# A change to a kernel

A Trainium2 kernel in raw Bass. Each change is traced through the code before it is run; then its result is given, and at the end why.

## The inputs

From the reference program:

~~~python
D_MODEL = 1024
BATCH = 1
SEQ = 256
DEPTH = 2
PLE_DIM = 256
N_EVEN = (DEPTH + 1) // 2
N_ODD = DEPTH // 2
SSD_HEADS = 16
SSD_HEAD_DIM = 64
SSD_INNER = SSD_HEADS * SSD_HEAD_DIM
SSD_GROUPS = 2
SSD_HPG = SSD_HEADS // SSD_GROUPS
SSD_STATE = 128
SSD_CONV = 4
SSD_CHUNK = 128
SSD_XBC = SSD_INNER + 2 * SSD_GROUPS * SSD_STATE
SC_DIM = 1024
SC_CONV = 3
MIX_IN = SSD_INNER + SSD_XBC + SSD_HEADS + 3 * SC_DIM
MIX_OUT = SSD_INNER + SC_DIM
ATTN_HEADS = 16
ATTN_KV_HEADS = 4
ATTN_GROUP = ATTN_HEADS // ATTN_KV_HEADS
ATTN_HEAD_DIM = 64
WINDOW = 128
ATTN_BLOCK = 128
QKV_DIM = (ATTN_HEADS + 2 * ATTN_KV_HEADS) * ATTN_HEAD_DIM
D_FF = ((8 * D_MODEL + 3 * 256 - 1) // (3 * 256)) * 256
ALPHA = (2 * DEPTH) ** 0.25
BETA = (8 * DEPTH) ** -0.25
LN_EPS = 1e-5
RMS_EPS = 1e-5
DEPTH_2 = 1
CHUNK = 64
D_MIX = D_MODEL
HEAD_DIM = 64
D_RWKV = D_MIX // 2
D_SB = D_MIX - D_RWKV
H_RWKV = D_RWKV // HEAD_DIM
H_SB = D_SB // HEAD_DIM
DECAY_LORA = 64
ICLR_LORA = 64
VRES_LORA = 32
def setup_inputs(seed=0):
    out = dict(first_inputs(seed))
    for name, value in second_inputs(seed + 1).items():
        if name != "x":
            out[name + "_2"] = value
    for name, value in third_inputs(seed + 2).items():
        if name != "x":
            out[name + "_3"] = value
    return out
def setup_inputs(seed=0):
    import zlib
    import numpy as np
    out = dict(_drawn_inputs(seed))
    spreads = {}
    factors = {'ssd_conv_b': 6.449,
     'ssd_d': 3.119,
     'ssd_norm_w': 8.0,
     'b_qkv': 5.614,
     'attn_sinks': 8.0,
     'b_o': 3.273,
     'b_ple_gate': 6.59,
     'norm1_g_2': 5.566,
     'norm2_g_2': 18.833,
     'decay_up_2': 4.528,
     'iclr_a0_2': 7.187,
     'k_k_2': 53.048,
     'k_a_2': 3.154,
     'lnx_w_2': 64.0,
     'lnx_b_2': 64.0,
     'q_norm_g_2': 33.081,
     'k_norm_g_2': 45.304,
     'sb_out_g_2': 54.048,
     'router_b_2': 53.896,
     'exp_b1_2': 41.088,
     'exp_b2_2': 64.0,
     'b_ada_3': 4.96,
     'g_pre_3': 3.423,
     'g_post_3': 37.76,
     'g_q_lat_3': 24.439,
     'g_kv_lat_3': 16.622,
     'b_merge_3': 64.0}
    for name, (base, spread) in spreads.items():
        noise = np.random.default_rng([zlib.crc32(name.encode()), seed]).standard_normal(out[name].shape)
        drawn = base * np.exp(spread * noise) if base else spread * noise
        out[name] = jnp.asarray(drawn.astype(out[name].dtype))
    for name, factor in factors.items():
        out[name] = (out[name] * factor).astype(out[name].dtype)
    return out
~~~

## The kernel

This version passes the check below. Parts that the changes do not touch are left out, as marked.

~~~python
import numpy as np
from contextlib import ExitStack
import concourse.bass as bass
from concourse import mybir
F32 = mybir.dt.float32
I32 = mybir.dt.int32
BF16 = mybir.dt.bfloat16
U32 = mybir.dt.uint32
ALU = mybir.AluOpType
ACT = mybir.ActivationFunctionType
AX = mybir.AxisListType.X
P = 128
TOK = 256
NB = TOK // P
D = 1024
DT = D // P
DEPTH = 2
PANEL = 256
# ... lines 19 to 29 left out
HD = 64
# ... lines 31 to 36 left out
RMS_EPS = 1e-6
# ... lines 38 to 55 left out
    at, out = 0, {}
# ... lines 57 to 75 left out
        half = width // 2
# ... lines 77 to 93 left out
    return np.concatenate([np.asarray(m[n], np.float32).reshape(P, w) for n, w in MATRICES], axis=1)
# ... lines 95 to 109 left out
class Signal:
    def __init__(self, sem):
        self.sem, self.base, self.raised = sem, 0, 0
    def at(self, n):
        return self.base + n
# ... lines 115 to 119 left out
    def close(self, n):
        self.base += n
class Core:
    def __init__(self, nc, a, ctx):
# ... lines 124 to 130 left out
        self.ps = ctx.enter_context(nc.psum_tensor("ps", [P, 8, 512], F32))
        self.panel_loaded = [self.counter(f"panel_loaded{s}") for s in range(RING)]
        self.panel_used = self.counter("panel_used")
        self.first_done = self.counter("first_tile_done")
        self.act_evac = self.counter("act_evac")
        self.dve_evac = self.counter("dve_evac")
        self.const_loaded = self.counter("const_loaded")
        self.chain = {e: self.counter(f"{e}_chain") for e in ("pe", "act", "dve", "pool")}
        self.sem_a, self.sem_b, self.sem_c, self.sem_d, self.sem_e = (
            self.counter(n) for n in ("stage_in", "stage_mid", "stage_exp", "stage_mul", "stage_out"))
        self.sem_f, self.sem_g, self.sem_h = self.counter("stage_aux"), self.counter("stage_aux2"), self.counter("stage_end")
        self.shared = [self.counter(f"layer_signal{i}") for i in range(64)]
        self.junk = self.sb("junk", [P, 1])
        self.rstd, self.gain = self.sb("norm_rstd", [P, TOK]), self.sb("norm_gain", [P, DT])
# ... lines 145 to 150 left out
    def sb(self, name, shape, dt=F32):
        return self.ctx.enter_context(self.nc.sbuf_tensor(name, shape, dt))
# ... lines 153 to 155 left out
        at, n = self.v_at[name]
        return self.vec[0:parts, at + i:at + i + 1]
    def vs(self, name):
        at, n = self.v_at[name]
        return self.vec[:, at:at + n]
    def m(self, name, i=0, w=None):
        at, n = self.m_at[name]
        w = w or min(n, P)
        return self.mat[:, at + i * w:at + i * w + w]
    def load_table(self, act, func):
        act.activation(self.junk[:, :], self.v("junk"), func)
    def block(self):
        return self.nc.Block(no_gpsimd_drain=True)
    def link(self, which, eng):
        sig = self.chain[which]
        def link(ins):
            sig.base += 1
            ins.then_inc(sig.sem, 1)
            eng.wait_ge(sig.sem, sig.base)
        return link
def next_panel(core, pe):
    i = core.turn
    slot = core.slot_of(i)
# ... lines 179 to 181 left out
def issue_panels(core, sp, upto):
    while core.issued < min(upto, len(core.stream)):
        i = core.issued
        name, j, k0, kn = core.stream[i]
        slot = core.slot_of(i)
# ... lines 187 to 191 left out
class NormTail:
    def __init__(self, core, out, src, gain, shift):
        self.core, self.out, self.src, self.gain, self.shift_of = core, out, src, gain, shift
        self.scaled, self.ready = core.sem_g, core.sem_h
    def sums(self, pe):
# ... lines 197 to 199 left out
    def root(self, dve):
        pass
    def scale(self, dve):
# ... lines 203 to 205 left out
    def shift(self, act):
# ... lines 207 to 209 left out
    def wait(self, pe, k):
        pe.wait_ge(self.ready.sem, self.ready.at(k + 1))
    def close(self):
        self.scaled.close(DT)
        self.ready.close(DT)
# ... lines 215 to 223 left out
class Woven:
    def __init__(self, programs):
        self.waiting = [[program, 0] for program in programs]
        self.slot = 0
# ... lines 228 to 233 left out
        while any(entry[1] is not None for entry in self.waiting):
            self.advance()
class Weave:
    def __init__(self, pe=(), act=(), dve=(), pool=()):
# ... lines 238 to 244 stand in the diff
    sources, hooks = {p[0]: p[1] for p in parts}, {p[0]: p[2] for p in parts if len(p) > 2}
    mine = []
    i = core.used
    while i < len(core.stream) and (core.stream[i][0] in sources or core.stream[i][0].startswith("ada")):
# ... lines 249 to 252 left out
    kt = {n: max([core.stream[i][2] + core.stream[i][3] for i in own if core.stream[i][0] == n]) for n in sources}
# ... lines 254 to 267 left out
    bank_of, reused, user = {}, {}, {}
# ... lines 269 to 276 left out
    core.wait_tile = wait_tile
    def wait_product(eng, i):
        n = unit_of[last_panel[i // 2]]
        if i % 2 == 0:
            eng.wait_ge(core.first_done.sem, core.first_done.at(n + 1))
        else:
            eng.wait_ge(core.panel_used.sem, core.panel_used.at(last_panel[i // 2] + 1))
    core.wait_product = wait_product
    core.bank_of_tile = lambda i: bank_of[unit_of[last_panel[i // 2]], i % 2]
    def wait_bank(pe, n, c):
        if reused[n, c] is not None:
            n, c = reused[n, c]
            q, i = units[n]
            if fast[q]:
                pe.wait_ge(seven.combined.sem, seven.combined.at(fast_panels.index(i) + 1))
            else:
                wait_tile(pe, 2 * q + c)
    with core.block() as block:
# ... lines 295 to 300 left out
        def _(pe):
# ... lines 302 to 304 left out
            for i in own:
                panel, j, k0, kn = core.stream[i]
                turn, w = next_panel(core, pe)
                assert turn == i, (turn, i)
                last = k0 + kn == kt[panel]
# ... lines 310 to 312 left out
                if fast[q]:
                    half, f = kn // 2, fast_panels.index(i)
                    for product in seven.ORDER:
# ... lines 316 to 319 left out
                        seven.wait(pe, product, f, panel, j, k0)
# ... lines 321 to 343 left out
                for c in range(0 if fast[q] or both else 2):
# ... lines 345 to 347 left out
                    if raw is not None and t < raw.COUNT:
                        for m, k in enumerate(raw.ORDER):
                            raw.before(pe, t, m)
                            mm = pe.matmul(core.ps[:, bank_of[n, c], 0:raw.WIDTH], w[:, k * PANEL + c * P:k * PANEL + c * P + P], raw.moving(k),
                                           start=(m == 0), stop=(m == DT - 1))
                    for k in range(kn if raw is None or t >= raw.COUNT else 0):
                        if raw is not None and t == raw.COUNT:
                            raw.wait(pe, k)
                        if source is not None and i == mine[0] and c == 0:
# ... lines 357 to 364 stand in the diff
                        mm.then_inc(core.first_done.sem, 1)
                    if last:
                        woven.advance()
            woven.rest()
            assert core.turn > mine[-1]
        def evacuations(eng, which):
# ... lines 371 to 374 left out
            for i, (e, take, after) in enumerate(tiles):
                q, c = i // 2, i % 2
                n = unit_of[last_panel[q]]
                if fast[q] and c == 0:
                    for panel in [panel for panel in own if pair_of[panel] == q]:
# ... lines 380 to 390 left out
                        eng.wait_ge(core.panel_used.sem, core.panel_used.at(panel + 1))
# ... lines 392 to 394 left out
                if e == which:
                    if fast[q]:
                        f = fast_panels.index(last_panel[q])
                        eng.wait_ge(seven.combined.sem, seven.combined.at(f + 1))
                        part = seven.tile(f, c)
                    else:
                        wait_product(eng, i)
                        part = core.ps[:, bank_of[n, c], 0:TOK]
                    take(eng, part).then_inc(evac[which].sem, 1)
# ... lines 404 to 438 left out
    core.used = mine[-1] + 1
# ... lines 440 to 446 left out
class SevenProducts:
# ... lines 448 to 453 left out
    def __init__(self, core, s, parts, signals):
        def sb(name, shape):
            return s.enter_context(core.nc.sbuf_tensor("seven_" + name, shape, F32))
        self.core, self.names, self.groups = core, tuple(parts), {}
        self.first_pair, self.moving_of, self.keepers = {}, {}, {}
        self.only = {}
# ... lines 460 to 466 left out
        self.stage, self.part = sb("stage", [P, 2, 2 * TOK]), sb("part", [P, 3 * P])
        self.second = sb("second", [P, P])
        self.summed, self.turned, self.copied, self.combined = signals
# ... lines 470 to 473 left out
    def wait(self, pe, product, f, name, j, k0):
        if product in self.SUMMED:
            pe.wait_ge(self.summed.sem, self.summed.at(4 * f + self.SUMMED[product]))
        if product in self.TURNED and j == self.first_pair[name]:
            pe.wait_ge(self.turned.sem, self.turned.at(4 * self.groups[name, k0] + self.TURNED[product]))
# ... lines 479 to 482 left out
        at = tile[0] * PANEL + tile[1] * P
# ... lines 484 to 489 left out
    def sums(self, pool, f, i, fast_panels):
        core, summed = self.core, self.summed
        slot, kn = core.slot_of(i), core.stream[i][3]
# ... lines 493 to 520 left out
    def combine_first(self, dve, link, n, one):
        part = self.part
# ... lines 523 to 529 left out
    def keep(self, dve, link, n, panel):
        name, j, k0, _ = panel
        dve.wait_ge(self.combined.sem, self.combined.at(n + 1))
        link(self.keepers[name](dve, j, k0, self.stage[:, n % 2, :].rearrange("p (t n) -> p t n", n=TOK)))
    def close(self, panels):
        self.summed.close(4 * panels)
        self.turned.close(4 * len(self.groups))
        self.copied.close(panels)
        self.combined.close(panels)
# ... lines 539 to 542 left out
        slot = 0
# ... lines 544 to 547 left out
def bcast(ap, shape):
    return ap.to_broadcast(shape)
def copy_tiles(core, dst, eng="act", func=None, bias=None, scale=1.0):
    def take(m):
        if eng == "dve":
            return lambda e, ps: e.tensor_copy(dst(m), ps)
        if bias is None:
            return lambda e, ps: e.activation(dst(m), ps, func or ACT.Copy, scale=scale)
        return lambda e, ps: e.activation(dst(m), ps, func or ACT.Identity, bias=bias(m), scale=scale)
    return take
class Loaded:
    def __init__(self, sig):
        self.sig = sig
    def wait(self, pe, k):
        if k == 0:
            pe.wait_ge(self.sig.sem, self.sig.at(16))
    def sums(self, pe):
# ... lines 565 to 567 left out
    def shift(self, act):
        pass
    def root(self, dve):
        pass
    def scale(self, dve):
        pass
    def close(self):
        pass
class RmsNorm(NormTail):
    def __init__(self, core, out, g, scale, shift):
        gs = core.gain
        super().__init__(core, out, core.x, lambda k: gs[:, k:k + 1], lambda k: shift[:, k:k + 1])
        self.g, self.one_less = g, scale
        self.squared, self.var, self.rooted, self.summed, self.inverse = core.sem_a, core.sem_b, core.sem_c, core.sem_d, core.sem_e
    def sums(self, pe):
        core = self.core
# ... lines 584 to 588 left out
        core = self.core
# ... lines 590 to 595 left out
        core = self.core
# ... lines 597 to 602 left out
    def close(self):
        super().close()
        self.squared.close(DT)
        for sig in (self.var, self.rooted, self.summed, self.inverse):
            sig.close(1)
def ssd_layer(core, run, s):
    nc, ps = core.nc, core.ps
    ident = core.m("ident")
    def sb(name, shape):
        return s.enter_context(nc.sbuf_tensor(name, shape, F32))
# ... lines 613 to 618 left out
    parts, part_of = (s.enter_context(nc.sbuf_tensor(name, [3 * 32, w], BF16)) for name, w in (("acs_parts", TOK), ("acs_select", 32)))
# ... lines 620 to 622 left out
    xd, sq, rstd = xbc, z, seg
# ... lines 624 to 630 left out
    def conv(link, dve, dst, src, w, n, bias=None):
# ... lines 632 to 639 left out
    tiles = []
    for t in range(XBC_T):
        def take(e, p_, t=t):
            if t >= 2:
                e.wait_ge(conv_done.sem, conv_done.at(t - 1))
            return e.activation(xbp[:, t % 2, 4:4 + TOK], p_, ACT.Copy)
# ... lines 646 to 651 left out
        def take(e, p_, t=t):
            e.wait_ge(core.act_evac.sem, core.act_evac.at(C0 + t + 1))
            return e.tensor_tensor(scp[:, t, 4:4 + TOK], scp[:, t, 4:4 + TOK], p_, ALU.mult)
        def after(e, link, wait_tile, t=t):
# ... lines 656 to 659 left out
        def take(e, p_, t=t):
            return e.tensor_tensor(y_sc[:, t, :], y_sc[:, t, :], p_, ALU.mult)
# ... lines 662 to 684 left out
        link = core.link("act", act)
# ... lines 686 to 706 left out
        link(dve.scalar_tensor_tensor(out=dt[:, :], in0=dt[:, :], scalar=0.0, in1=ab[:, :], op0=ALU.max, op1=ALU.add))
        link(dve.tensor_scalar(ab[:, :], dt[:, :], acc[:, 0:1], -1.0, ALU.mult, ALU.mult))
        for c in range(NB):
            link(dve.tensor_tensor_scan(acs[:, c * P:c * P + P], core.m("ones")[0:16, :],
                                        ab[:, c * P:c * P + P], 0.0, ALU.mult, ALU.add))
# ... lines 712 to 743 left out
        for n, src in enumerate([dt[:, 0:P], dt[:, P:2 * P], acs[:, 0:P], acs[:, P:2 * P], dte[:, :]]):
# ... lines 745 to 789 left out
        for part in range(3):
# ... lines 791 to 825 left out
        link = core.link("dve", dve)
# ... lines 827 to 918 left out
    def close():
        for sig, n in ((acs_split, 1), (x_loaded, 16), (dtw_loaded, 16), (vec_loaded, 16), (mat_loaded, 16), (core.sem_e, 1)):
            sig.close(n)
        for sig, n in zip(core.shared, (1, 1, 1, XBC_T, 3, 1, 1, NB, NB, 1, 1, 1, 1, 1, *(SSD_HEADS,) * 5, DT, DT, DT, 1, 1, 1, DT, 1, 1)):
            sig.close(n)
# ... lines 924 to 927 left out
    def __init__(self, core, run, n, g, b, first, alpha, split, fill, kept=()):
        self.core, self.run, self.n, self.first, self.alpha, self.fill = core, run, n, first, alpha, fill
# ... lines 930 to 932 left out
        self.sem = dict(zip(names, (*core.shared[28:40], *core.shared[61:63])))
# ... lines 934 to 937 left out
    def wait(self, eng, name, i):
        sig = self.sem[name]
        before = self.added_before if name == "x_added_up" else self.n * self.each[name]
        eng.wait_ge(sig.sem, sig.at(before + i))
    def inc(self, name):
        return self.sem[name].sem, 1
# ... lines 944 to 946 left out
        def take(e, p):
            x = self.core.x[:, m, :]
            if m < 6 and self.alpha != 1.0 and not self.split and m // 2 not in self.kept:
                return e.scalar_tensor_tensor(out=x, in0=x, scalar=self.alpha, in1=p, op0=ALU.mult, op1=ALU.add)
            return e.tensor_tensor(x, x, p, ALU.add)
# ... lines 952 to 958 left out
        core, ps, x, sq, ones = self.core, self.core.ps, self.core.x, self.run.sq, self.core.m("ones")
# ... lines 960 to 992 left out
        core, x, sq = self.core, self.core.x, self.run.sq
# ... lines 994 to 1008 left out
        core, x, run = self.core, self.core.x, self.run
# ... lines 1010 to 1016 left out
        core, ps, x, run, rstd = self.core, self.core.ps, self.core.x, self.run, self.core.rstd
        link = core.link("dve", dve)
        def across(t, n):
            return bcast(t[:, :].unsqueeze(1), [P, n, TOK])
        summed = 4 if self.split else 5
# ... lines 1022 to 1036 left out
        link(dve.scalar_tensor_tensor(out=late, in0=late, scalar=self.alpha, in1=across(run.shift, 2), op0=ALU.mult, op1=ALU.add))
# ... lines 1038 to 1048 left out
        link(dve.scalar_tensor_tensor(out=run.shift[:, :], in0=run.offset[:, :], scalar=-1.0, in1=run.offset[:, :], op0=ALU.mult,
                                      op1=ALU.mult))
# ... lines 1051 to 1055 left out
            dve.tensor_tensor(part, part, across(run.offset, 4), ALU.add).then_inc(*self.inc("moved"))
# ... lines 1057 to 1067 left out
    def __init__(self, core, run, first):
        self.core, self.run, self.first = core, run, first
        self.squared, self.var, self.rooted, self.summed, self.inverse = core.sem_a, core.sem_b, core.sem_c, core.sem_d, core.sem_e
    def tensor(self, pe):
        core = self.core
# ... lines 1073 to 1087 left out
        core = self.core
# ... lines 1089 to 1095 left out
    def close(self):
        self.squared.close(DT)
        for sig in (self.var, self.rooted, self.summed, self.inverse):
            sig.close(1)
ADA_BANK = 3
class Modulations:
    def __init__(self, core, run):
        self.core, self.run = core, run
        self.rows_ready, self.folded = core.shared[40:42]
        self.last = {name: max(i for i, p in enumerate(core.stream) if p[0] == name) for name in ("ada2", "ada3")}
    def step(self, pe):
        core = self.core
# ... lines 1108 to 1122 left out
        core, ps, rows = self.core, self.core.ps, self.run.rows
        half = out.shape[-1] // 2
# ... lines 1125 to 1143 left out
    def __init__(self, core, signals, prob, pt, st, mask):
        self.core, self.prob, self.pt, self.st, self.mask = core, prob, pt, st, mask
        names = ("scored", "largest", "shifted", "exped", "summed_up", "inverted", "normed", "turned", "copied", "weighed", "stored")
        self.sem = dict(zip(names, signals))
    def wait(self, eng, name, n):
        eng.wait_ge(self.sem[name].sem, self.sem[name].at(n))
    def inc(self, name):
        return self.sem[name].sem, 1
    def close(self, pairs):
        for name, sig in self.sem.items():
            sig.close(2 * pairs if name in ("scored", "largest") else pairs)
    def scores(self, pe, p):
        ps, S, W = self.core.ps, self.SCORE_AT, self.W
# ... lines 1157 to 1169 left out
        ps, ident = self.core.ps, self.core.m("ident")
# ... lines 1171 to 1219 left out
    def store(self, dve, p):
        self.wait(dve, "weighed", p + 1)
        out = self.core.ps[:, self.TURN_AT:self.TURN_AT + 2, self.W:self.W + P]
        self.keep(dve, p, out).then_inc(*self.inc("stored"))
# ... lines 1224 to 1240 left out
    def __init__(self, core, run):
        super().__init__(core, core.shared[42:53], run.prob, run.att_pt, run.st, "band")
        self.run = run
        self.v_turned, self.v_copied = core.shared[53:55]
# ... lines 1245 to 1327 left out
    def __init__(self, core, s, bias):
        self.core, self.bias = core, bias
        self.rest = s.enter_context(core.nc.sbuf_tensor("bias_rest", [BIAS_PARTS * N_EXPERTS, N_BIAS], F32))
        self.loaded, self.cast, self.left = core.shared[58:61]
# ... lines 1332 to 1355 left out
    def close(self):
        for sig, n in ((self.loaded, 16 * BIAS_PARTS), (self.cast, 2), (self.left, 2)):
            sig.close(n)
# ... lines 1359 to 1364 left out
        def sb(name, shape):
            return s.enter_context(core.nc.sbuf_tensor(name, shape, F32))
# ... lines 1367 to 1413 left out
        def take(e, ps, m=m):
            core.wait_tile(e, first + m)
            return e.tensor_tensor(gate[:, m, :], gate[:, m, :], ps, ALU.mult)
# ... lines 1417 to 1441 left out
            def take(e, p):
                e.wait_ge(run.residual_ready.sem, run.residual_ready.at(m + 1))
                return add(e, p)
# ... lines 1445 to 1620 left out
    def wait(eng, name, n):
        eng.wait_ge(sem[name].sem, sem[name].at(n))
    def inc(name):
        return sem[name].up()
# ... lines 1625 to 2128 left out
    def wait(eng, name, n):
        eng.wait_ge(sem[name].sem, sem[name].at(n))
    def inc(name):
        return sem[name].sem, 1
    def diagonal(t):
        return t.rearrange("p (i n) -> p i n", n=P)[:, 0:3:2]
# ... lines 2135 to 2319 left out
    def __init__(self, core, y):
        self.core, self.y = core, y
        self.views = []
# ... lines 2323 to 2354 left out
        def sb(name, shape):
            return s.enter_context(core.nc.sbuf_tensor("unscaled_" + name, shape, F32))
# ... lines 2357 to 2360 left out
    def at(self, eng, name, n):
        eng.wait_ge(self.sem[name].sem, self.sem[name].at(n))
    def inc(self, name):
        return self.sem[name].sem, 1
# ... lines 2365 to 2376 left out
    def wait(self, pe, k):
        self.at(pe, "h_ready", k + 1)
    def gpsimd(self, pool):
        pool.tensor_copy(self.xg[:, :, TOK], self.core.mod3[:, 0:8]).then_inc(*self.inc("columns"))
# ... lines 2381 to 2413 left out
    def take(self, t):
        def take(act, ps):
            self.at(act, "scaled", t + 1)
            return act.activation(self.first_tiles[t], self.first_tiles[t], ACT.Identity, bias=self.added[:, t:t + 1])
        return ("act", take, None)
# ... lines 2419 to 2424 left out
    def __init__(self, sig, eng, u, per_turn):
        self.sig, self.eng, self.u, self.per_turn, self.n = sig, eng, u, per_turn, 0
# ... lines 2427 to 2432 left out
def mixture_of_experts(core, h, halves_of_y, modulation, bias, ring, rw):
# ... lines 2434 to 2440 left out
    with ExitStack() as s:
        def sb(name, shape, dt=F32):
            return s.enter_context(nc.sbuf_tensor("moe_" + name, shape, dt))
# ... lines 2444 to 2573 left out
        def sb2(name, shape, dt=F32):
            return s.enter_context(nc.sbuf_tensor("route_" + name, shape, dt))
# ... lines 2576 to 2611 left out
        with core.block() as block:
# ... lines 2613 to 2732 left out
            def _(dve):
# ... lines 2734 to 2857 left out
                last = last_pair(dve)
# ... lines 2859 to 2869 left out
            def _(sp):
# ... lines 2871 to 2903 left out
                last = last_pair(sp)
# ... lines 2905 to 2910 left out
class ExpertRing:
    def __init__(self, core, s):
# ... lines 2913 to 2926 left out
    def panel(self, j, odd=0):
# ... lines 2928 to 2963 left out
class Block3:
    def __init__(self, core, s):
        def sb(name, shape, dt=F32):
            return s.enter_context(core.nc.sbuf_tensor("third_" + name, shape, dt))
# ... lines 2968 to 2974 left out
        self.mb = sb("moba_qkv", [P, 12, TOK])
        self.q, self.kv = sb("mla_q", [P, DT, TOK]), sb("mla_kv", [P, DT + 4, TOK])
        self.merge = sb("merge", [P, 2 * DT, TOK])
        self.half_bias, self.gg = sb("half_bias", [P, 2 * DT]), sb("gg", [P, DT])
        self.part = sb("part", [P, 2, TOK])
        self.vt = sb("vt", [P, 2, NB, 4 * P])
        self.prob, self.pt = sb("prob", [P, 2, 2, 3 * P]), sb("pt", [P, 2, 3 * P])
# ... lines 2982 to 2988 stand in the diff
    ps, ident = core.ps, core.m("ident")
    lat, z, mb, q, kv, merge, part, vt = b3.lat, b3.z, b3.mb, b3.q, b3.kv, b3.merge, b3.part, b3.vt
    names = ("squared", "lat_summed", "lat_var", "lat_root", "lat_inverse", "lat_scaled", "angles_done", "sines_done", "swapped", "taken",
             "roped", "keyed", "v_turned", "v_copied", "biases_ready")
    sem = dict(zip(names, core.shared))
    b3.sem = sem
    def wait(eng, name, n):
        eng.wait_ge(sem[name].sem, sem[name].at(n))
    def inc(name):
        return sem[name].sem, 1
    tiles = [lat[:, 3, :]] + [q[:, t, :] for t in range(DT)] + [mb[:, 4 * (i % 2) + i // 2, :] for i in range(MB_ROPES)]
    source = [4] + [b3.Q0 + t + (t // 4) * 2 + 1 for t in range(DT)] + [
# ... lines 3001 to 3008 left out
    def rotations(pe):
        for i, t in enumerate(tiles):
            yield rope_slot[i]
            if i == MLA_ROPES:
                wait(pe, "v_copied", 2)
            if i == MLA_ROPES + 4:
                wait(pe, "v_copied", 4)
            if i >= 2:
                wait(pe, "taken", i if i >= MLA_ROPES else i - 1)
            pe.wait_ge(core.act_evac.sem, core.act_evac.at(source[i]))
            pe.matmul(ps[:, bank(i), 0:TOK], core.m(turned(i)), t, start=True, stop=True).then_inc(*inc("swapped"))
    def tensor(pe):
        yield 4
        wait(pe, "squared", 1)
# ... lines 3023 to 3029 left out
    def values(pe):
        for n in range(4):
            kind, b = divmod(n, NB)
# ... lines 3033 to 3041 left out
            src = kv[:, DT:, :] if kind == 0 else mb[:, 8:12, :]
# ... lines 3043 to 3061 left out
    def vector(dve):
# ... lines 3063 to 3073 left out
        rs = b3.lat_rs
# ... lines 3075 to 3079 left out
        dve.reciprocal(rs[:, :], rs[:, :]).then_inc(*inc("lat_inverse"))
# ... lines 3081 to 3085 left out
        for i, t in enumerate(tiles):
# ... lines 3087 to 3091 left out
            dve.tensor_tensor(part[:, i % 2, :], ps[:, bank(i), 0:TOK], sin, ALU.mult).then_inc(*inc("taken"))
            link(dve.tensor_tensor(t, t, cos, ALU.mult))
            wait(dve, "taken", i + 1)
            dve.tensor_tensor(t, t, part[:, i % 2, :], ALU.add).then_inc(*inc("roped"))
    def gpsimd(pool):
        wait(pool, "roped", 1)
        for t in range(DT):
            pool.wait_ge(core.act_evac.sem, core.act_evac.at(b3.K0[t] + 1))
            pool.tensor_copy(kv[64:96, t, :], lat[64:96, 3, :]).then_inc(*inc("keyed"))
        yield
    def close():
        for name, n in zip(names, (1, 1, 1, 1, 1, 3, 1, 1, MLA_ROPES + MB_ROPES, MLA_ROPES + MB_ROPES, MLA_ROPES + MB_ROPES, DT, 4, 4, 1)):
            sem[name].close(n)
# ... lines 3105 to 3116 left out
            link(dve.tensor_scalar(out, b3.ang, PI, -PI, ALU.min, ALU.max))
def paired_attention(core, b3):
    ps, ident = core.ps, core.m("ident")
    PAIRS, MLA, W = 8, 4, 3 * P
    prob, pt, st = b3.prob, b3.pt, b3.st
# ... lines 3122 to 3128 stand in the diff
    def wait(eng, name, n):
        eng.wait_ge(sem[name].sem, sem[name].at(n))
    def inc(name):
        return sem[name].sem, 1
    def operands(p, e):
        if p < MLA:
            return b3.q[:, 2 * p + e, :], b3.kv[:, 2 * p + e, :]
# ... lines 3136 to 3140 left out
    def tensor(pe):
        def scores(p):
            if p == 0:
                b3.wait(pe, "lat_var", 1)
            if p >= 1:
                wait(pe, "shifted", p)
            if p < MLA:
                b3.wait(pe, "roped", 1 + 2 * p + 2)
                b3.wait(pe, "keyed", 2 * p + 2)
            else:
                b3.wait(pe, "roped", MLA_ROPES + 2 * (p - MLA) + 2)
# ... lines 3152 to 3156 left out
        def turn(p):
            wait(pe, "normed", p + 1)
            wait(pe, "normed_late", p + 1)
            if p == 0:
                b3.wait(pe, "taken", MLA_ROPES)
            if p >= 1:
                wait(pe, "stored", p)
# ... lines 3164 to 3167 left out
        def weigh(p):
            wait(pe, "copied", p + 1)
            b3.wait(pe, "v_copied", 2 * (p // MLA) + 2)
# ... lines 3171 to 3181 left out
    def vector(dve):
        def shift(p):
# ... lines 3184 to 3197 left out
            dve.tensor_scalar(t[:, 1, :], t[:, 0, :], -1.0, None, ALU.mult).then_inc(*inc("shifted"))
        def normalise(p):
            pr, t = prob[:, p % 2], st[:, p % 2]
            wait(dve, "exped", p + 1)
            dve.reciprocal(t[:, 3, :], t[:, 2, :]).then_inc(*inc("inverted"))
# ... lines 3203 to 3207 left out
        def store(p):
            wait(dve, "summed", p + 1)
            o, z = (t[:, p, :].rearrange("p (b n) -> p b n", n=P) for t in (b3.o, b3.z))
            dve.tensor_tensor(o, ps[:, TURN_AT:TURN_AT + 2, W:W + P], z, ALU.mult).then_inc(*inc("stored"))
# ... lines 3212 to 3216 left out
    def scalar(act):
        def exponentials(p):
            pr, t = prob[:, p % 2], st[:, p % 2]
            wait(act, "shifted", p + 1)
            for b, (lo, hi) in enumerate(spans):
                for e in range(2):
                    x = act.activation(pr[:, e, lo:hi], pr[:, e, lo:hi], ACT.Exp, bias=t[:, 1, 2 * b + e:2 * b + e + 1],
                                       accum_out=t[:, 2, 2 * b + e:2 * b + e + 1])
            x.then_inc(*inc("exped"))
        def normalise(p):
# ... lines 3227 to 3229 left out
            for e in range(2):
                x = act.activation(pr[:, e, lo:hi], pr[:, e, lo:hi], ACT.Copy, scale=t[:, 3, e:e + 1])
            x.then_inc(*inc("normed"))
        def copy(p):
            wait(act, "turned", p + 1)
            if p >= 1:
                wait(act, "summed", p)
# ... lines 3237 to 3288 stand in the diff
        def silu(ms):
            return [("act", copy_tiles(core, lambda m: z[:, m, :], func=ACT.Silu)(m), None) for m in ms]
        def merge_gate(m):
            return ("act", lambda e, p: e.activation(merge[:, m, :], p, ACT.Tanh, bias=b3.half_bias[:, m:m + 1], scale=0.5), None)
        def mla_out(m):
            return ("dve", lambda e, p: e.scalar_tensor_tensor(out=y[:, m, :], in0=merge[:, m, :], scalar=1.0, in1=p, op0=ALU.add,
                                                               op1=ALU.mult), None)
        def moba_out(m):
            gated = merge[:, DT + m, :]
            def take(e, p):
                return e.scalar_tensor_tensor(out=gated, in0=gated, scalar=1.0, in1=p, op0=ALU.add, op1=ALU.mult)
            def after(e, link, wait_tile):
# ... lines 3301 to 3347 stand in the diff
        with ExitStack() as s:
            bias = s.enter_context(nc.sbuf_tensor("bias_parts", [BIAS_PARTS * N_EXPERTS, N_BIAS], BF16))
            first_block(core, bias)
            second_block(core, bias)
        third_block(core)
def tokens_last(x):
    return np.ascontiguousarray(x.reshape(x.shape[0], -1, P).transpose(2, 1, 0))
# ... lines 3355 to 3373 left out
def layout(i):
# ... lines 3375 to 3426 left out
    q_lat, kv_lat, k_rope, z_mla, q_mb, k_mb, v_mb, z_mb, merge = np.split(
# ... lines 3428 to 3438 left out
    a["positions"] = np.ascontiguousarray(np.broadcast_to(f["positions_3"].astype(np.int32).reshape(1, TOK), (P, TOK)))
    return a
def kernel(**inputs):
    import concourse.bacc as bacc
    from concourse.bass_utils import run_bass_kernel_spmd
    nc = bacc.Bacc("TRN2", target_bir_lowering=False, num_devices=1, dynamic_dma_scratch_size=1024)
# ... lines 3445 to 3452 stand in the diff
~~~

## The check

Each version is built for the chip and then run in the instruction-level simulator with its race detector on. The run must end, and the outputs must be finite and agree with the reference within bounds. A version can fail by a data race, a semaphore race, a deadlock, NaN or inf, wrong values, a read of memory that it has not written, or a refusal by the build. The simulator fills memory that was never written with NaN and refuses most reads of bytes that still belong to an earlier tile.

## Change 1, to the kernel above

~~~diff
--- before.py
+++ after.py
@@ -238,7 +238,7 @@
         self.programs = {"pe": pe, "act": act, "dve": dve, "pool": pool}
     def on(self, which, eng):
         return Woven([program(eng) for program in self.programs[which]])
-def linear(core, name, src, tiles, head=None, act_work=None, pool_work=None, source=None, sync_work=None, weave=None, banks=4, seven=None, raw=None, by_rows=()):
+def linear(core, name, src, tiles, head=None, act_work=None, pool_work=None, source=None, sync_work=None, weave=None, banks=4, seven=None, raw=None, by_rows=(), by_tokens=()):
     nc = core.nc
     weave = weave or Weave()
     parts = [(name, src)] if src is not None else name
@@ -357,8 +357,11 @@
                             source.wait(pe, k)
                         if hook is not None and c == 0:
                             hook(pe, k0 + k)
-                        mm = pe.matmul(core.ps[:, bank_of[n, c], 0:TOK], w[:, k * PANEL + c * P:k * PANEL + c * P + P],
-                                       sources[panel](k0 + k), start=(k0 + k == 0), stop=(k0 + k == kt[panel] - 1))
+                        if panel in by_tokens:
+                            held, moved = sources[panel](k0 + k)[:, c * P:c * P + P], w[:, k * PANEL:k * PANEL + PANEL]
+                        else:
+                            held, moved = w[:, k * PANEL + c * P:k * PANEL + c * P + P], sources[panel](k0 + k)
+                        mm = pe.matmul(core.ps[:, bank_of[n, c], 0:TOK], held, moved, start=(k0 + k == 0), stop=(k0 + k == kt[panel] - 1))
                     if c == 1:
                         mm.then_inc(core.panel_used.sem, 1)
                     elif last:
@@ -2982,7 +2985,10 @@
         self.st = sb("st", [P, 2, 4, 4])
         self.o = sb("o", [P, 8, TOK])
         self.lat_sq = self.merge[:, 0:3, :]
-        self.y, self.out, self.out_sq = self.h, self.mb[:, 0:DT, :], self.q
+        self.y = self.h
+        self.x_rows, self.out_rows = sb("x_rows", [P, NB, D]), sb("out_rows", [P, NB, D])
+        self.gg_row = sb("gg_row", [P, D])
+        self.row_sums, self.row_var = sb("row_sums", [P, NB, 4]), sb("row_var", [P, NB, 2])
 ROPE_BANK, SCORE_AT, TURN_AT = 3, 4, 6
 MLA_ROPES, MB_ROPES = 9, 8
 def projections(core, b3):
@@ -3122,7 +3128,7 @@
     names = ("scored", "shifted", "exped", "inverted", "normed", "normed_late", "turned", "copied", "summed", "stored")
     sem = dict(zip(names, core.shared[15:]))
     largest = core.chain["pool"]
-    SCORE = (28, 35, 42, 45, 48, 51, 54, 57)
+    SCORE = (27, 33, 42, 45, 48, 51, 54, 57)
     TURN = (34, 41, 44, 47, 50, 53, 56, 59)
     WEIGH = (40, 42, 45, 48, 51, 54, 57, 62)
     spans = ((0, P), (P, W))
@@ -3237,52 +3243,137 @@
             act.activation(pt[:, :, :], ps[:, TURN_AT:TURN_AT + 2, 0:W], ACT.Copy).then_inc(*inc("copied"))
         steps = sorted([(SCORE[p], 1, p, exponentials) for p in range(PAIRS)] + [(SCORE[p] + 1, 0, p, normalise) for p in range(PAIRS)] + [
             (TURN[p], 2, p, copy) for p in range(PAIRS)], key=lambda x: x[:2])
+        yield SCORE[0] - 3
+        core.load_table(act, ACT.Exp)
         for slot, _, p, step in steps:
             yield slot
             step(p)
     def close():
         for name in names:
             sem[name].close(2 * PAIRS if name == "scored" else PAIRS)
-    b3.stored = sem["stored"]
+    b3.stored, b3.shifted = sem["stored"], sem["shifted"]
     return tensor, scalar, vector, close
-def last_norm(core, b3, first):
-    ps, x = core.ps, core.x
-    out, sq, rs = b3.out, b3.out_sq, core.rstd
-    squared, var, root, summed, inverse, added = core.sem_a, core.sem_b, core.sem_c, core.sem_d, core.sem_e, core.sem_f
-    def tensor(pe):
-        for m in range(DT):
-            yield min(first + m + 1, first + DT - 1)
-            pe.wait_ge(squared.sem, squared.at(m + 1))
-            mm = pe.matmul(ps[:, 4, 0:TOK], core.m("ones"), sq[:, m, :], start=(m == 0), stop=(m == DT - 1))
-        mm.then_inc(summed.sem, 1)
-    def scalar(act):
-        yield first - 1
+class LastNorm:
+    X_SLOTS, GG_SLOT, X_BANKS = (61, 63, 65, 67), 70, (3, 4, 5, 3)
+    def __init__(self, core, b3, first):
+        self.core, self.b3, self.first = core, b3, first
+        names = ("squared", "var", "root", "gg_on_diagonal", "gg_spread", "added", "x_turned", "x_copied")
+        self.sem = dict(zip(names, (core.sem_a, core.sem_b, core.sem_c, core.sem_d, core.sem_e, core.sem_f, core.sem_g, core.sem_h)))
+        self.sem["gg_copied"] = core.shared[39]
+    def wait(self, eng, name, n):
+        eng.wait_ge(self.sem[name].sem, self.sem[name].at(n))
+    def inc(self, name):
+        return self.sem[name].sem, 1
+    def diagonal(self):
+        return self.b3.out_rows[:, 0, :].rearrange("p (k n) -> p k n", n=P)
+    def tensor(self, pe):
+        core, b3 = self.core, self.b3
+        for g, slot in enumerate(self.X_SLOTS):
+            yield slot
+            if g == 0:
+                b3.wait(pe, "taken", MLA_ROPES + MB_ROPES)
+                b3.wait(pe, "v_copied", 4)
+                pe.wait_ge(b3.shifted.sem, b3.shifted.at(8))
+            if g == 3:
+                self.wait(pe, "x_copied", 1)
+            for i in range(4):
+                c, k = divmod(4 * g + i, DT)
+                mm = pe.transpose(core.ps[:, self.X_BANKS[g], i * P:i * P + P], core.x[:, k, c * P:c * P + P], core.m("ident"))
+            mm.then_inc(*self.inc("x_turned"))
+        yield self.GG_SLOT
+        self.wait(pe, "gg_on_diagonal", 1)
+        self.wait(pe, "x_copied", 3)
+        for k in range(DT):
+            mm = pe.matmul(core.ps[:, 4 + k // 4, k % 4 * P:k % 4 * P + P], core.m("ones"), self.diagonal()[:, k, :], start=True, stop=True)
+        mm.then_inc(*self.inc("gg_spread"))
+    def gpsimd(self, pool):
+        yield 30
+        b3 = self.b3
+        b3.wait(pool, "biases_ready", 1)
+        b3.wait(pool, "keyed", DT)
+        pool.tensor_tensor(self.diagonal(), bcast(self.core.m("ident").unsqueeze(1), [P, DT, P]),
+                           bcast(b3.gg[:, :].unsqueeze(2), [P, DT, P]), ALU.mult).then_inc(*self.inc("gg_on_diagonal"))
+    def scalar(self, act):
+        core, b3 = self.core, self.b3
+        flat = b3.x_rows[:, :, :].rearrange("p c n -> p (c n)")
+        for g, slot in enumerate(self.X_SLOTS):
+            yield slot
+            self.wait(act, "x_turned", g + 1)
+            act.activation(flat[:, 512 * g:512 * g + 512], core.ps[:, self.X_BANKS[g], :], ACT.Copy).then_inc(*self.inc("x_copied"))
+        yield self.GG_SLOT
+        self.wait(act, "gg_spread", 1)
+        for i in range(2):
+            act.activation(b3.gg_row[:, 512 * i:512 * i + 512], core.ps[:, 4 + i, :], ACT.Copy).then_inc(*self.inc("gg_copied"))
         core.load_table(act, ACT.Sqrt)
-        yield first + DT - 1
-        act.wait_ge(var.sem, var.at(1))
-        act.activation(rs[:, :], rs[:, :], ACT.Sqrt).then_inc(root.sem, 1)
-        for half in range(2):
-            act.wait_ge(added.sem, added.at(half + 1))
-            act.dma_start(core.a["out"][:, 4 * half:4 * half + 4, :], x[:, 4 * half:4 * half + 4, :]).then_inc(core.const_loaded.sem, 16)
-        act.wait_ge(core.const_loaded.sem, core.const_loaded.at(48))
-    def vector(dve):
-        yield first + DT - 1
-        dve.wait_ge(summed.sem, summed.at(1))
-        dve.tensor_scalar(rs[:, :], ps[:, 4, 0:TOK], 1.0 / D, RMS_EPS, ALU.mult, ALU.add).then_inc(var.sem, 1)
-        dve.wait_ge(root.sem, root.at(1))
-        dve.reciprocal(rs[:, :], rs[:, :]).then_inc(inverse.sem, 1)
-        dve.wait_ge(inverse.sem, inverse.at(1))
-        link = core.link("dve", dve)
-        for half in range(2):
-            part = slice(4 * half, 4 * half + 4)
-            link(dve.tensor_tensor(out[:, part, :], out[:, part, :], bcast(rs[:, :].unsqueeze(1), [P, 4, TOK]), ALU.mult))
-            dve.tensor_tensor(x[:, part, :], x[:, part, :], out[:, part, :], ALU.add).then_inc(added.sem, 1)
-    return tensor, scalar, vector
+        for t in range(DT):
+            yield self.first + t
+            q, c = divmod(t, NB)
+            core.wait_product(act, self.first + t)
+            act.activation(b3.q[:, t, :], core.ps[:, core.bank_of_tile(self.first + t), 0:PANEL], ACT.Square, scale=0.5,
+                           accum_out=b3.row_sums[:, c, q:q + 1]).then_inc(*self.inc("squared"))
+            if q == 3:
+                self.wait(act, "var", c + 1)
+                act.activation(b3.row_var[:, c, 1:2], b3.row_var[:, c, 1:2], ACT.Sqrt).then_inc(*self.inc("root"))
+    def take(self, t):
+        b3 = self.b3
+        q, c = divmod(t, NB)
+        part = slice(q * PANEL, q * PANEL + PANEL)
+        def take(dve, ps):
+            if t == 0:
+                self.wait(dve, "gg_copied", 2)
+            if t < 5:
+                self.wait(dve, "squared", t + 1)
+            return dve.tensor_tensor(b3.out_rows[:, c, part], ps, b3.gg_row[:, part], ALU.mult)
+        return ("dve", take, None)
+    def vector(self, dve):
+        b3 = self.b3
+        link = self.core.link("dve", dve)
+        sums, var, x, out = b3.row_sums, b3.row_var, b3.x_rows, b3.out_rows
+        def before_last(c):
+            self.wait(dve, "squared", 5 + c)
+            link(dve.tensor_reduce(var[:, c, 0:1], sums[:, c, 0:3], AX, ALU.add))
+            link(dve.tensor_scalar(var[:, c, 0:1], var[:, c, 0:1], 1.0 / D, RMS_EPS, ALU.mult, ALU.add))
+        def variance(c):
+            self.wait(dve, "squared", 7 + c)
+            dve.scalar_tensor_tensor(out=var[:, c, 1:2], in0=sums[:, c, 3:4], scalar=1.0 / D, in1=var[:, c, 0:1], op0=ALU.mult,
+                                     op1=ALU.add).then_inc(*self.inc("var"))
+        def inverse(c):
+            self.wait(dve, "root", c + 1)
+            link(dve.reciprocal(var[:, c, 1:2], var[:, c, 1:2]))
+        def add(c, half):
+            part = slice(512 * half, 512 * half + 512)
+            dve.scalar_tensor_tensor(out=x[:, c, part], in0=out[:, c, part], scalar=var[:, c, 1:2], in1=x[:, c, part], op0=ALU.mult,
+                                     op1=ALU.add).then_inc(*self.inc("added"))
+        for c in range(NB):
+            yield self.first + 4 + c
+            before_last(c)
+        yield self.first + 6
+        self.wait(dve, "x_copied", 4)
+        variance(0)
+        inverse(0)
+        add(0, 0)
+        yield self.first + 7
+        variance(1)
+        add(0, 1)
+        inverse(1)
+        add(1, 0)
+        add(1, 1)
+    def store(self, sp):
+        core, x = self.core, self.b3.x_rows
+        for n in range(2 * NB):
+            c, half = divmod(n, 2)
+            self.wait(sp, "added", n + 1)
+            sp.dma_start(core.a["out"][:, c, 512 * half:512 * half + 512], x[:, c, 512 * half:512 * half + 512]).then_inc(core.const_loaded.sem, 16)
+        sp.wait_ge(core.const_loaded.sem, core.const_loaded.at(80))
+    def close(self):
+        for name, n in (("squared", DT), ("var", 2), ("root", 2), ("gg_on_diagonal", 1), ("gg_spread", 1), ("added", 4), ("x_turned", 4),
+                        ("x_copied", 4), ("gg_copied", 2)):
+            self.sem[name].close(n)
 def third_block(core):
     nc, x = core.nc, core.x
     with ExitStack() as s:
         b3 = Block3(core, s)
-        lat, z, mb, q, kv, merge, o, y, out, h = b3.lat, b3.z, b3.mb, b3.q, b3.kv, b3.merge, b3.o, b3.y, b3.out, b3.h
+        lat, z, mb, q, kv, merge, o, y, h = b3.lat, b3.z, b3.mb, b3.q, b3.kv, b3.merge, b3.o, b3.y, b3.h
         start = UnscaledStart(core, s, h, [lat[:, m, :] for m in range(4)])
         def plain(dst, ms):
             return [("act", copy_tiles(core, lambda m: dst[:, m, :])(m), None) for m in ms]
@@ -3301,47 +3392,42 @@
                 wait_tile(e, OB0 + m)
                 e.tensor_tensor(y[:, m, :], y[:, m, :], gated, ALU.add).then_inc(y_ready.sem, 1)
             return ("dve", take, after)
-        def scaled_out(m):
-            def take(e, p):
-                e.activation(b3.out_sq[:, m, :], p, ACT.Square, scale=0.5).then_inc(core.sem_a.sem, 1)
-                return e.activation(out[:, m, :], p, ACT.Copy, scale=b3.gg[:, m:m + 1])
-            return ("act", take, None)
         tiles = ([start.take(t) for t in range(start.COUNT)] + plain(mb, range(4)) + silu(range(4)) + plain(q, range(4)) + silu((4, 5)) + plain(q, range(4, 8))
                  + silu((6, 7)) + plain(kv, range(4)) + plain(mb, (4, 5)) + plain(kv, range(8, 12)) + plain(mb, (6, 7))
                  + plain(kv, range(4, 8)) + plain(mb, range(8, 12)) + [merge_gate(m) for m in range(16)])
         OM0 = len(tiles)
         OB0, OUT0 = OM0 + DT, OM0 + 2 * DT
-        tiles += [mla_out(m) for m in range(DT)] + [moba_out(m) for m in range(DT)] + [scaled_out(m) for m in range(DT)]
+        last = LastNorm(core, b3, OUT0)
+        tiles += [mla_out(m) for m in range(DT)] + [moba_out(m) for m in range(DT)] + [last.take(t) for t in range(DT)]
         b3.Q0, b3.MQ0, b3.MK0, b3.V0, b3.MV0, b3.K0 = 12, 4, 28, 30, 40, (24, 25, 26, 27, 36, 37, 38, 39)
         pe_work, act_work, dve_work, pool_work, close = projections(core, b3)
         def wait(eng, name, n):
             eng.wait_ge(b3.sem[name].sem, b3.sem[name].at(n))
         b3.wait = wait
         pe_att, act_att, dve_att, close_att = paired_attention(core, b3)
-        pe_last, act_last, dve_last = last_norm(core, b3, OUT0)
         y_ready = core.shared[25]
         def outputs(pe):
             yield OM0 - 1
             pe.wait_ge(b3.stored.sem, b3.stored.at(4))
             yield OB0 - 1
             pe.wait_ge(b3.stored.sem, b3.stored.at(8))
-            yield OUT0 - 1
-            pe.wait_ge(y_ready.sem, y_ready.at(DT))
         def positions(act):
             act.dma_start(b3.pos_int[:, :], core.a["positions"]).then_inc(core.const_loaded.sem, 16)
         def merge_biases(act):
             yield 43
             wait(act, "biases_ready", 1)
+        def joined(pe, k):
+            pe.wait_ge(y_ready.sem, y_ready.at(k + 1))
         sources = [("w_in3", lambda k: h[:, k, :]), ("w_uq", lambda k: lat[:, k, :]), ("w_ukv", lambda k: lat[:, 2, :]),
-                   ("w_om", lambda k: o[:, k, :]), ("w_ob", lambda k: o[:, 4 + k, :]), ("w_out3", lambda k: y[:, k, :])]
-        linear(core, sources, None, tiles, act_work=positions, banks=3, raw=start,
-               weave=Weave((*pe_work, pe_att, outputs, pe_last), (start.shift, act_work, act_att, merge_biases, act_last),
-                           (dve_work, dve_att, dve_last), (pool_work,)))
+                   ("w_om", lambda k: o[:, k, :]), ("w_ob", lambda k: o[:, 4 + k, :]), ("w_out3", lambda k: y[:, k, :], joined)]
+        linear(core, sources, None, tiles, act_work=positions, sync_work=last.store, banks=3, raw=start, by_tokens=("w_out3",),
+               weave=Weave((*pe_work, pe_att, outputs, last.tensor), (start.shift, act_work, act_att, merge_biases, last.scalar),
+                           (dve_work, dve_att, last.vector), (pool_work, last.gpsimd)))
+        last.close()
         close()
         close_att()
-        for sig, n in ((core.sem_a, DT), (core.sem_b, 1), (core.sem_c, 1), (core.sem_d, 1), (core.sem_e, 1), (core.sem_f, 2), (y_ready, DT)):
-            sig.close(n)
-        core.const_loaded.close(48)
+        y_ready.close(DT)
+        core.const_loaded.close(80)
 def blocks_kernel(nc, a):
     with ExitStack() as ctx:
         core = Core(nc, a, ctx)
@@ -3445,8 +3531,8 @@
     arrays = layout(inputs)
     a = {n: nc.dram_tensor(f"{n}_dram", v.shape, mybir.dt.from_np(v.dtype), kind="ExternalInput").ap()
          for n, v in arrays.items()}
-    a["out"] = nc.dram_tensor("out_dram", (P, DT, TOK), F32, kind="ExternalOutput").ap()
+    a["out"] = nc.dram_tensor("out_dram", (P, NB, D), F32, kind="ExternalOutput").ap()
     blocks_kernel(nc, a)
     r = run_bass_kernel_spmd(nc, [{f"{n}_dram": v for n, v in arrays.items()}], core_ids=[0])
     out = r.results[0]["out_dram"]
-    return np.ascontiguousarray(out.transpose(2, 1, 0)).reshape(1, TOK, D)
+    return np.ascontiguousarray(out.transpose(1, 0, 2)).reshape(1, TOK, D)
~~~

### Trace

1. Hunks in order.
- `linear` gains `by_tokens`.
- For `w_out3` the matmul swaps operands: `held` is y[:, c*128:+128], `moved` is 256 weight columns. The output shape stays [128, 256].
- `Block3` drops `out` and `out_sq` and adds `x_rows`, `out_rows`, `gg_row`, `row_sums`, `row_var`.
- `SCORE` starts 27, 33 instead of 28, 35.
- An Exp table load is added at slot 24, and `b3.shifted` is exported.
- `LastNorm` replaces `last_norm`. It touches banks 3, 4, 5, sem_a to sem_h, `shared[39]` and `const_loaded`.
- `scaled_out` and the wait `y_ready.at(DT)` go. The hook `joined`, `sync_work=last.store` and new closes arrive.
- The output becomes (P, NB, D).

2. Tile numbers. Q0 = 12 gives COUNT = 4. The list has 4+4+4+4+2+4+2+4+2+4+2+4+4 = 44 tiles plus 16 gates, so OM0 = 60, OB0 = 68, OUT0 = 76 and the last tile is 83. With `banks=3`, the tiles from 4 on leave bank 3 onwards to other work, such as the woven programs. The allocation lines are left out.

3. SBUF growth per partition is 8192+8192+4096+32+16 = 20528 bytes. The rings and other tensors are left out, so the total cannot be formed. A refusal for space stays an open risk.

4. Transposes on TensorE.
- g=0, slot 61, bank 3 (ROPE_BANK): waits `taken` 17, `v_copied` 4, `shifted` 8. The rope reads of PSUM raise `taken`, so they are finished.
- Banks 4 and 5 (SCORE_AT) are released by `shifted`, as `wait(pe, "shifted", p)` in `scores` shows. The exponentials read `pr` in SBUF.
- g=3 reuses bank 3 after `x_copied` 1. The gg matmuls reuse banks 4 and 5 after `x_copied` 3.
- Indices: 4g+i runs 0..15 and c, k = divmod(.,8), so g=1 is c=0, k=4..7 and lands at flat 512..1023, which matches `x_rows`.
- Several start=True writes share a bank, but none accumulates. The Trainium skill, "PSUM — Partial Sum Buffer", states that the first-matmul flag clears bits and leaves data, so earlier columns survive.
- fp32 transposes write 4-byte elements, so the writes are legal.

5. Deadlock from slot 61? SCORE[7] = 57 puts shift(7) before slot 61 on VectorE, and it needs `scored`, raised at TensorE slot 57. At slot 70 TensorE waits for the Pool program from slot 30, which needs `biases_ready` and `keyed` 8 (tile 39). Nothing there depends on slot 70. The earlier SCORE slots need `roped` 3 and 5 and `keyed` 2 and 4, whose kv tiles are 24..27. Tile 27 lies before slot 33. `rope_slot` is left out, so the rope timing cannot be traced.

6. Diagonal. Pool writes `out_rows[:, 0, :]` from SBUF operands only. `b3.gg` is guarded by `biases_ready`; its writer is left out. TensorE reads the diagonal after `gg_on_diagonal`. VectorE overwrites `out_rows[:, 0, 0:256]` in take(0) after `gg_copied` 2, which follows `gg_spread`. Later takes stand behind that wait in the VectorE queue. ones^T times ident*gg gives out[m, n] = gg[n, k], feature k*128+n, so `gg_row` is a correct broadcast.

7. Squares and takes on one bank. ScalarE reads the bank of tile 76+t after `wait_product`, and VectorE reads the same bank in take(t). The code has `if t < 5: self.wait(dve, "squared", t + 1)`. What orders t = 5, 6, 7? The Trainium skill's page "PSUM — Partial Sum Buffer" warns that a ScalarE read colliding with a VectorE read in one bank is an error. The old code has `yield first + DT - 1` followed by work needing the last tile's evacuation, so slot n runs after tile n on TensorE, where `advance` follows each tile's last matmul. The evacuation side of `advance` is left out. The new ScalarE code pairs `yield self.first + t` with `wait_product(first + t)`.
- If VectorE slot n runs before take(n): before_last(0) at slot 80 waits `squared` 5, before_last(1) at 81 waits 6 before take(5), variance(0) at 82 waits 7 before take(6), and variance(1) at 83 waits 8. But add(0,1) then reads `out[:, 0, 512:1024]` after take(6), while add(1,1) would read tile 7's columns before take(7).
- If slot n runs after take(n): take(5) follows only `squared` 5, so square(5) and take(5) are unordered.

8. Resolving the two readings. In the old `scalar`, the squares rose inside the ScalarE takes. At `yield first + DT - 1` ScalarE waited `var`, which needs `summed`, which needs `squared` 8 from take(7) on ScalarE itself. That passes only if slot 83 runs after take 83 on the evacuating engine. Under a before-take reading it would deadlock, unless the last slot is reached only through `rest()`. Two alignments therefore remain.
- Alignment A: slot n runs after take(n).
- Alignment B: slot n runs just before take(n), with 83 deferred. This is inconsistent with a simple counter, since take(83) exists in the loop.
- An alignment with slot n after take(n+1) is unlikely, because `merge_biases` at 43 is meant to precede tile 44's use of `half_bias`. That line fits A exactly: slot 43 after take 43, before take 44. `outputs` with `yield OM0 - 1` fits it too.
Alignment A stands, and `wait_tile` usage does not contradict it.

9. VectorE order under A: take(4) [squared 5], before_last(0) [5], take(5), before_last(1) [6], take(6), variance(0) [7], add(0,0), take(7), variance(1) [8]. Takes 5, 6 and 7 each come before the wait for their own square. ScalarE's slot 81 runs square(5) after `wait_product(81)`, and VectorE's take(5) starts after the same `wait_product`. ScalarE never waits for `dve_evac`. Both engines read the bank of tile 81, released by the same increment, with no order between them. The same holds for tiles 82 and 83. This is a read-against-read bank conflict; whether the detector flags two reads, the Trainium skill does not say.

10. Bank reuse. `wait_bank` waits only for the take of the tile three back. Tiles 76..80 have their banks reused by 79..83, and for these t<5 the take follows the square, so the TensorE write follows the ScalarE read. Tiles 81..83 are never overwritten. The bound `t < 5` covers write-after-read exactly and leaves the reads of step 9 concurrent.

11. Same-engine reads on VectorE. add(0,0) reads takes 0 and 2, and linked instructions lie between them. add(0,1) reads take(6), which precedes the link in inverse(0). add(1,1) reads take(7); the link in inverse(1) waits only for the reciprocal's own increment, which is later in a strict FIFO. variance(c) reads `var[:, c, 0:1]` after links. `b3.q` is overwritten by squares long after `shifted` 8. `row_sums` gets each column once.

12. Counts. `squared` 8, `var` 2, `root` 2, `added` 4, `x_turned` 4, `x_copied` 4, `gg_copied` 2 all match the closes. `const_loaded` gets 16+4*16 = 80. The hook waits `y_ready` k+1 at c == 0, and c == 1 follows in matmul order. ScalarE waits `var` 1 after square(6), and VectorE raises it after `squared` 7, so there is no cycle. The scale 0.5 and the gg factor are kept.

13. Weighing. Indices, counts and write hazards close. The unordered ScalarE and VectorE reads of the banks of tiles 81 to 83 are the fault shown by the printed lines, met on any schedule as a missing order. SBUF space is an earlier but unproven risk. The forecast is a PSUM bank conflict reported as a race.

Verdict before the run: it fails with a data race (chance of passing: 42 in 100).

### Result

The version failed with a data race.

~~~text
PsumBankConflict: PSUM bank conflict (core 0): Activation READ(ps) and the earlier DVE READ(ps) both use PSUM bank 0, partitions 0-31, and nothing orders them: the earlier instruction is DVE instruction #2015 and engine Activation is only synchronized with DVE instructions through #2010.
Prior Instruction I-14140 : DVE TensorTensor wait:S[panel_used]>=218 out=[dt.float32@third_out_rows_set+1536:[[2048, 128], [1, 256]]] in=[dt.float32@ps_set:[[4096, 128], [1, 256]], dt.float32@third_gg_row_set+512:[[1024, 128], [1, 256]]] op=AluOpType.mult  update:S[dve_evac]++1
Current Instruction I-13724 : ACT Activation wait:S[panel_used]>=218 out=[dt.float32@third_mla_q_set+1280:[[2048, 128], [1, 256]], dt.float32@third_row_sums_set+6:[[8, 128], [1, 1]]] in=[dt.float32@ps_set:[[4096, 128], [1, 256]], 0, 0.5, 0] func=ActivationFunctionType.Square  update:S[stage_in]++1
~~~

## Trying a fix

Step 9 found it. DVE #2015 is take(5) (`out_rows` offset 1536), and ACT I-13724 is square(5) (`q` offset 1280, `row_sums` 6). Both read bank 0 after `panel_used` 218. Line `if t < 5:` exempts takes 5 to 7; all three need their squares first.

~~~diff
--- before.py
+++ after.py
@@ -3322,6 +3322,5 @@
             if t == 0:
                 self.wait(dve, "gg_copied", 2)
-            if t < 5:
-                self.wait(dve, "squared", t + 1)
+            self.wait(dve, "squared", t + 1)
             return dve.tensor_tensor(b3.out_rows[:, c, part], ps, b3.gg_row[:, part], ALU.mult)
         return ("dve", take, None)
~~~

Every take now follows the ScalarE read of its own bank. No cycle appears: square(6) precedes the wait for `var` 1, which VectorE raises after take(6); square(7) follows that root and precedes the wait for `var` 2. Increment counts and space stay unchanged. The remaining risk is a fault hidden behind this one, in the final adds, the stores or the values; the printed lines show none, so passing is likely. Chance of passing: 88 in 100.

The patched version passed the check.

The run confirms that the unconditional wait removes the report and that no second fault follows in the simulator; the patched version was not run on a chip. The patch cures the fault: the overlap of takes 5 to 7 with their squares, which it rules out, is the fault itself. "all three need their squares first" is too strong: each pair needs an order, in either direction. That `var` 1 follows take(6) rests on the left-out `advance` lines.

## Why change 1 failed

The rule that decides the case comes from the Trainium skill, "PSUM — Partial Sum Buffer": two engines may not access one bank and quadrant at once, reads against reads included. A shared wait for TensorE orders neither reader behind the other. Before the change, `scaled_out` made both reads on ScalarE alone.

On a chip (not run) harm is to be expected where the two reads overlap in time: that page reports status 1004 on trn2 and says that colliding readers mostly get wrong data.

The trace in hindsight. Step 9 decided the case. The result settles its open question, since the detector flags read against read, and the build settles that the SBUF growth of step 3 fits.

The result fits alignment A of step 8, which was inferred because `advance` is left out. Step 10's "three back" rested on left-out bank allocation; bank 0 for tile 81 fits it. Step 5 on `rope_slot` and step 6 on the writer of `b3.gg` also rested on left-out lines. The conflicts named for tiles 82 and 83 were not reported separately; the patched version orders them too.

To carry over. When a change gives one PSUM bank and quadrant two readers on different engines, check for every tile index that one read waits, directly or through other waits, for the other's completion. A guard sized only for bank reuse by later matmuls can leave the last tiles' reads unordered.
